# A change to a kernel

A Trainium2 kernel in Tile. Each change is traced through the code before it is run; then its result is given, and at the end why.

## The inputs

From the reference program:

~~~python
D_MODEL = 1024
BATCH = 1
SEQ = 512
DEPTH = 2
MLSTM_HEADS = 4
MLSTM_DH = 64
MLSTM_CHUNK = 64
CONV_K = 4
HGRN_HEADS = 4
HGRN_DK = 64
HGRN_DV = 64
HGRN_CHUNK = 32
SWA_Q_HEADS = 8
SWA_KV_HEADS = 2
SWA_DH = 64
WINDOW = 128
ROPE_THETA = 500000.0
ROT_DIM = SWA_DH // 4
D_FF = 4 * D_MODEL
PLE_DIM = 256
EPS = 1e-6
MLSTM_W = MLSTM_HEADS * MLSTM_DH
HGRN_KW = HGRN_HEADS * HGRN_DK
HGRN_VW = HGRN_HEADS * HGRN_DV
SWA_QW = SWA_Q_HEADS * SWA_DH
SWA_KVW = SWA_KV_HEADS * SWA_DH
MIX_W = MLSTM_W + HGRN_VW + SWA_QW
IN_SPLITS = (MLSTM_W, MLSTM_W, MLSTM_W, MLSTM_W, MLSTM_HEADS, MLSTM_HEADS,
             HGRN_KW, HGRN_KW, HGRN_VW, HGRN_VW, SWA_QW, SWA_KVW, SWA_KVW)
IN_W = 4 * MLSTM_W + 2 * MLSTM_HEADS + 2 * HGRN_KW + 2 * HGRN_VW + SWA_QW + 2 * SWA_KVW
HEAD_DIM = 64
MIX_WIDTH = D_MODEL
A_HEADS = 4
DIFF_QK_DIM = HEAD_DIM // 2
DIFF_V_DIM = HEAD_DIM
B_HEADS = 6
C_HEADS = 6
DILATED_PATTERNS = ((128, 1), (512, 4), (2048, 16))
Q_BLOCK = 128
D_FF_2 = 2816
def setup_inputs(seed=0):
    out = dict(first_inputs(seed))
    for name, value in second_inputs(seed + 1).items():
        if name != "x":
            out[name + "_2"] = value
    return out
def setup_inputs(seed=0):
    import zlib
    import numpy as np
    out = dict(_drawn_inputs(seed))
    spreads = {}
    factors = {'mlstm_conv_b': 6.907,
     'mlstm_norm_g': 3.499,
     'hgrn_lb_logits': 8.0,
     'hgrn_norm_g': 3.157,
     'swa_q_norm_g': 8.0,
     'swa_k_norm_g': 8.0,
     'swa_sinks': 5.84,
     'ple_norm_g': 7.245,
     'ple_post_norm_g': 2.716,
     'b_mod_2': 4.057,
     'g_attn_2': 8.0,
     'diff_lambda_2': 8.0,
     'subln_g_2': 36.64,
     'forget_bias_2': 30.765,
     'g_mlp_2': 8.0,
     'conv_b_2': 8.0,
     'g_final_2': 8.308}
    for name, (base, spread) in spreads.items():
        noise = np.random.default_rng([zlib.crc32(name.encode()), seed]).standard_normal(out[name].shape)
        drawn = base * np.exp(spread * noise) if base else spread * noise
        out[name] = jnp.asarray(drawn.astype(out[name].dtype))
    for name, factor in factors.items():
        out[name] = (out[name] * factor).astype(out[name].dtype)
    return out
~~~

## The kernel

This version passes the check below. Parts that the changes do not touch are left out, as marked.

~~~python
import math
from contextlib import ExitStack, contextmanager, nullcontext
import numpy as np
import concourse.bass as bass
import concourse.tile as tile
from concourse import mybir
F32 = mybir.dt.float32
F32R = mybir.dt.float32r
BF16 = mybir.dt.bfloat16
I32 = mybir.dt.int32
AF = mybir.ActivationFunctionType
ALU = mybir.AluOpType
AX = mybir.AxisListType
PSUM = bass.MemoryType.PSUM
DRAM = bass.MemoryType.DRAM
P = 128
S = 512
NT = S // P
D = 1024
NF = D // P
DEPTH = 2
EPS = 1e-6
SUB_EPS = 1e-5
PAUSES = {
# ... lines 25 to 28 left out
LAZY = (1,)
HALF_UP = (0,)
BIG = -1.0e30
HSLOT = 1024
FULL = (slice(0, S),)
HALVES = (slice(0, S // 2), slice(S // 2, S))
N_TOK1 = (256, 256, 256, 264, 256, 256, 256)
O_SWA, O_MV, O_HI, O_MO, O_HG = 0, 768, 1032, 1288, 1544
NB1 = sum(N_TOK1)
ROW1G = 256 + 256 + 64 + 64 + 8
SWA_ORDER = (0, 4, 1, 5, 2, 6, 3, 7)
N_TOK2 = (192,) * 6 + (196, 194) + (256, 256, 256)
ROW2 = 128 + 64
DFF2 = 2816
NF2 = DFF2 // P
CH2 = (6, 6, 5, 5)
def _rows(ap, shape):
    return ap.broadcast_to(shape)
class Builder:
    def __init__(self, ctx, tc, d, out, cfg=None):
# ... lines 49 to 51 left out
        pool = lambda n, **k: ctx.enter_context(tc.tile_pool(name=n, bufs=1, **k))
        self.cp, self.gp, self.wp, self.sp = pool("cp"), pool("gp"), pool("wp"), pool("sp")
# ... lines 54 to 58 left out
        xa = cp.tile([P, NF * S], F32, name="x")
# ... lines 60 to 66 left out
        self.ident = cp.tile([P, P], F32, name="ident")
        nc.gpsimd.dma_start(self.ident, d["c_ident"])
        self.ones = cp.tile([P, P], F32, name="ones")
        nc.vector.memset(self.ones, 1.0)
        self.R1 = cp.tile([P, S], F32, name="R1")
        self.rt1 = cp.tile([P, NT], F32, name="rt1")
        self.mod = [cp.tile([P, 48], F32, name=f"mod{l}") for l in range(DEPTH)]
        self.v1 = [self.load_vec(cp, "vec1", l, [P, 32], f"vec1_{l}", eng=nc.scalar) for l in range(DEPTH)]
    def pool(self, name):
        return self.tc.tile_pool(name=name, bufs=1, reuse_waits="tile")
    def slot(self, which, dt=F32):
        return self.gp.tile([P, S], dt, name="slot" + which, tag=which, bufs=16)
    @contextmanager
    def wide(self):
        old, self.banks = self.banks, ("mm", "S", "T")
        yield
        self.banks = old
    def mm(self):
        self.nmm += 1
        return self.ps(self.banks[self.nmm % len(self.banks)])
    def tmp(self):
        return self.sp.tile([P, S], F32, name="tmp", tag="tmp", bufs=4)
    def ps(self, tag, shape=(P, S), name=None):
        bufs = {'mm': 3, 'S': 2, 'T': 2, 'o': 1}[tag]
        return self.pp.tile(list(shape), F32, name=name or "ps_" + tag, tag="ps_" + tag, bufs=bufs)
    def rsqrt(self, pool, out, src, scale, eps, n, name, gp=False):
        nc = self.nc
        v = pool.tile([P, n], F32, name=name + "_v", tag="rs_v%d" % n, bufs=2)
        t = pool.tile([P, n], F32, name=name + "_t", tag="rs_t%d" % n, bufs=2)
        nc.vector.tensor_scalar(v, src, -0.5 * scale, -0.5 * eps, ALU.mult, ALU.add)
        (nc.gpsimd if gp else nc.vector).tensor_scalar(out.bitcast(I32), v.bitcast(I32), -0.5, float(0x1EF759DF), ALU.mult, ALU.add)
        for _ in range(3):
            if gp:
                nc.gpsimd.tensor_tensor(t, out, out, ALU.mult)
                nc.gpsimd.tensor_tensor(t, t, v, ALU.mult)
                nc.gpsimd.tensor_scalar(t, t, 1.5, None, ALU.add)
                nc.gpsimd.tensor_tensor(out, t, out, ALU.mult)
                continue
            nc.vector.tensor_tensor(t, out, out, ALU.mult)
            nc.vector.tensor_tensor(t, t, v, ALU.mult)
            nc.vector.scalar_tensor_tensor(out, t, 1.5, out, ALU.add, ALU.mult)
    def split(self, hi, lo, src, eng=None):
        nc = self.nc
        nc.scalar.copy(hi, src)
        nc.vector.tensor_tensor(lo, src, hi.bitcast(F32), ALU.subtract)
    def wload(self, name, idx, n, tiles=None, parts=2, ahead=True):
        nc, wp = self.nc, self.wp
        hs, step = [], n // parts
        if tiles:
            mt = [tiles() for _ in range(-(-n // S))]
        with self.tc.high_priority() if ahead else nullcontext():
            for j in range(parts):
                raw = wp.tile([P, HSLOT], F32, name="wr", tag="wr", bufs=3)[:, :step]
                nc.sync.dma_start(raw, self.d[name][idx][:, j * step:(j + 1) * step])
                if not tiles:
                    hi = wp.tile([P, HSLOT], F32R, name="wh", tag="wh", bufs=4)[:, :step]
                    lo = wp.tile([P, HSLOT], F32R, name="wl", tag="wl", bufs=4)[:, :step]
                    self.split(hi, lo, raw)
                    hs.append((hi, lo))
                    continue
                o = j * step
                while o < (j + 1) * step:
                    c = min(S - o % S, (j + 1) * step - o)
                    u = slice(o % S, o % S + c)
                    self.split(*(t[:, u] for t in mt[o // S]), raw[:, o - j * step:o - j * step + c])
                    o += c
        if not tiles:
            return lambda o, c: tuple(t[:, o % step:o % step + c] for t in hs[o // step])
        return lambda o, c: tuple(t[:, o % S:o % S + c] for t in mt[o // S])
    def mtile(self, pool):
        return (pool.tile([P, S], F32R, name="m_h", tag="m_h", bufs=self.nm),
                pool.tile([P, S], F32R, name="m_l", tag="m_l", bufs=self.nm))
    def mm3(self, out, prs):
        nc = self.nc
        n = len(prs)
        for i, (ah, al, bh, bl) in enumerate(prs):
            nc.tensor.matmul(out, ah, bh, start=i == 0, stop=False)
            nc.tensor.matmul(out, ah, bl, start=False, stop=False)
            nc.tensor.matmul(out, al, bh, start=False, stop=i == n - 1)
    def feat_group(self, w, kt, ng, act, sink, m0=0, parts=FULL):
        for sl in parts:
            for m in range(ng):
                pt = self.mm()[:, :sl.stop - sl.start]
                self.mm3(pt, [w((m * kt + k) * P, P) + (act[k][0][:, sl], act[k][1][:, sl]) for k in range(kt)])
                self.tick(3 * kt * (sl.stop - sl.start))
                self.emit(sink, m0 + m, pt, sl)
    def tok_group(self, w, kt, c, act, sink, ts=range(NT)):
        for t in ts:
            pt = self.mm()[:, :c]
            tt = slice(t * P, t * P + P)
            self.mm3(pt, [(act[k][0][:, tt], act[k][1][:, tt]) + w(k * c, c) for k in range(kt)])
            self.tick(3 * kt * c)
            self.emit(sink, t, pt)
    @contextmanager
    def held(self, left):
        self.late = []
        with self.wide():
            yield
        self.flush(left)
        late, self.late = self.late, None
        for sink, args in late:
            sink(*args)
    def emit(self, sink, *args):
        if self.late is None:
            sink(*args)
        else:
            self.late.append((sink, args))
    def start(self, steps):
        self.flush(1)
        next(steps)
        pause = PAUSES.get(self.nstart, (9000, 15000))
        self.nstart += 1
        self.pend.append([steps, 0.0, pause[0], pause[1]])
    def tick(self, work):
        if self.pend:
            self.pend[0][1] += work
            if self.pend[0][1] >= self.pend[0][2]:
                self.step()
    def step(self):
        self.pend[0][1:3] = 0.0, self.pend[0][3]
        try:
            next(self.pend[0][0])
        except StopIteration:
            self.pend.pop(0)
    def flush(self, left=0):
        while len(self.pend) > left:
            self.step()
    def norm_stats(self, xs, sl, R, rt, gp=True):
        nc = self.nc
        half = lambda tag, bufs: self.sp.tile([P, S // 2], F32, name=tag, tag=tag, bufs=bufs)
        acc = half("n_acc", 2)
        ts = range(sl.start // P, sl.stop // P)
        for i, x in enumerate(xs):
            if i == 0:
                nc.scalar.activation(acc, x[:, sl], AF.Square)
                continue
            sq = self.tmp()[:, 0:S // 2]
            nc.scalar.activation(sq, x[:, sl], AF.Square)
            nc.vector.tensor_tensor(acc, sq, acc, ALU.add)
        yield
        pt = self.ps("mm")
        for u in range(2):
            nc.tensor.matmul(pt[:, u:u + 1], acc[:, u * P:u * P + P], self.ones[:, 0:1], start=True, stop=True)
        self.rsqrt(self.sp, rt[:, ts[0]:ts[-1] + 1], pt[:, 0:2], 1.0 / D, EPS, 2, "n", gp)
        dg = half("n_dg", 1)
        for u, t in enumerate(ts):
            nc.scalar.activation(dg[:, u * P:u * P + P], self.ident, AF.Copy, scale=rt[:, t:t + 1])
        yield
        pr = self.ps("mm")
        nc.tensor.matmul(pr[:, 0:S // 2], self.ones, dg, start=True, stop=True)
        nc.scalar.copy(R[:, sl], pr[:, 0:S // 2])
    def load_vec(self, pool, name, idx, shape, tag, bufs=1, dt=F32, bc=None, eng=None):
        t = pool.tile(shape, dt, name=tag, tag=tag, bufs=bufs)
        src = self.d[name] if idx is None else self.d[name][idx]
        if bc:
            src = src.partition_broadcast(bc)
        (eng or self.nc.gpsimd).dma_start(t, src)
        return t
    def hsplit(self, act, g, sl):
        nc = self.nc
        for i in range(NF):
            h, l = act[i][0][:, sl], act[i][1][:, sl]
            nc.scalar.activation(h, self.x[i][:, sl], AF.Copy, scale=g[:, i:i + 1])
            nc.vector.scalar_tensor_tensor(l, self.x[i][:, sl], g[:, i:i + 1], h.bitcast(F32), ALU.mult, ALU.subtract)
    def pairs(self, sets):
        return [(self.slot(w, F32R), self.slot(w, F32R)) for w in sets]
    def pre_scaled(self, g, sets, R, rt, lazy=False):
        st = {}
        def half(sl):
            if not st:
                st["act"] = self.pairs(sets)
            self.hsplit(st["act"], g, sl)
            if lazy:
                yield
            yield from self.norm_stats(self.x, sl, R, rt)
        half.st = st
        return half
    def pre_normed(self, g, shift, sets):
        st, nc = {}, self.nc
        def half(sl):
            if not st:
                st["act"] = self.pairs(sets)
            yield from self.norm_stats(self.x, sl, self.R1, self.rt1)
            for i in range(NF):
                h, l = st["act"][i][0][:, sl], st["act"][i][1][:, sl]
                t = self.tmp()[:, sl]
                nc.vector.scalar_tensor_tensor(t, self.x[i][:, sl], g[:, i:i + 1], self.R1[:, sl], ALU.mult, ALU.mult)
                nc.scalar.activation(h, t, AF.Identity, bias=shift[:, i:i + 1])
                nc.vector.scalar_tensor_tensor(l, t, shift[:, i:i + 1], h.bitcast(F32), ALU.add, ALU.subtract)
        half.st = st
        return half
    def block1_consts(self, pool):
        nc, d = self.nc, self.d
        self.c_swam = self.load_vec(pool, "c_swam", None, [P, 256], "c_swam")
        self.c_lvl = self.load_vec(pool, "c_lvl", None, [P, 7 * 64], "c_lvl", dt=I32)
    def rope1(self, pool):
        nc = self.nc
        pos = pool.tile([P, NT], I32, name="pos")
        nc.gpsimd.dma_start(pos, self.d["posT"])
        inv = pool.tile([P, 8], F32, name="inv")
        nc.gpsimd.dma_start(inv, self.d["c_inv"].partition_broadcast(P))
        pf = pool.tile([P, NT], F32, name="pf")
        nc.vector.tensor_copy(pf, pos)
        ang = pool.tile([P, NT, 8], F32, name="ang")
        for t in range(NT):
            nc.vector.tensor_scalar(ang[:, t, :], inv, pf[:, t:t + 1], None, ALU.mult)
        ang2 = ang.rearrange("p t f -> p (t f)")
        k = pool.tile([P, NT * 8], F32, name="rk")
        r = pool.tile([P, NT * 8], F32, name="rr")
        magic = 1.5 * 2.0 ** 23
        nc.vector.tensor_scalar(k, ang2, 1.0 / (2 * math.pi), None, ALU.mult)
        nc.vector.tensor_scalar(k, k, magic, None, ALU.add)
        nc.vector.tensor_scalar(k, k, -magic, None, ALU.add)
        tp = 2 * math.pi
        c1 = 6.28125
        c2 = float(np.float32(np.round((tp - c1) * 2 ** 19) / 2 ** 19))
        c3 = float(np.float32(tp - c1 - c2))
        nc.vector.scalar_tensor_tensor(r, k, -c1, ang2, ALU.mult, ALU.add)
        nc.vector.scalar_tensor_tensor(r, k, -c2, r, ALU.mult, ALU.add)
        nc.vector.scalar_tensor_tensor(r, k, -c3, r, ALU.mult, ALU.add)
        lim = float(np.nextafter(np.float32(math.pi), np.float32(0)))
        rc = pool.tile([P, NT * 8], F32, name="rc")
        gt = pool.tile([P, NT * 8], F32, name="rg")
        nc.vector.tensor_scalar(rc, r, math.pi / 2, None, ALU.add)
        nc.vector.tensor_scalar(gt, rc, math.pi, None, ALU.is_gt)
        nc.vector.scalar_tensor_tensor(rc, gt, -tp, rc, ALU.mult, ALU.add)
        nc.vector.tensor_scalar(r, r, lim, -lim, ALU.min, ALU.max)
        nc.vector.tensor_scalar(rc, rc, lim, -lim, ALU.min, ALU.max)
        self.cc = pool.tile([P, NT, 16], F32, name="cc")
        self.ss = pool.tile([P, NT, 16], F32, name="ss")
        r3 = r.rearrange("p (t f) -> p t f", f=8)
        c3_ = rc.rearrange("p (t f) -> p t f", f=8)
        nc.scalar.activation(self.cc[:, :, 0:8], c3_, AF.Sin)
        nc.scalar.activation(self.ss[:, :, 8:16], r3, AF.Sin)
        nc.vector.tensor_copy(self.cc[:, :, 8:16], self.cc[:, :, 0:8])
        nc.vector.tensor_scalar(self.ss[:, :, 0:8], self.ss[:, :, 8:16], -1.0, None, ALU.mult)
    def pre_in1(self, l):
        X, _ = self.sets if l == 0 else self.sets[::-1]
        return self.pre_scaled(self.v1[l][:, 0:8], (X,) * NF, self.R1, self.rt1)
    def block1_layer(self, l, nxt):
        if l == 0:
            pre = self.pre_in1(0)
            for sl in HALVES:
                self.start(pre(sl))
        else:
            pre = self.pre1
        _, Y = self.sets
        with self.pool(f"b1m{l}") as mp:
            mid = self.pre_scaled(self.v1[l][:, 8:16], (Y,) * NF, self.R1, self.rt1, l in LAZY)
            self.mixers1(l, mp, pre.st["act"], mid)
        if self.cfg.get("stop") == ("mix1", l):
            return
        with self.pool(f"b1f{l}") as fp, self.wide():
            self.mlp1(l, fp, mid.st["act"], nxt)
        self.sets = self.sets[::-1]
    def mixers1(self, l, mp, act, nxt):
        nc = self.nc
        X, Y = self.sets
        R, rt = self.R1, self.rt1
        fv = self.load_vec(mp, "feat1", l, [P, 28], "feat1")
        fb = self.load_vec(mp, "fbias1", l, [4, 1], "fbias1")
        row = self.load_vec(mp, "row1g", l, [P, ROW1G], "row1g", bc=P)
        def bias(off, n):
            t = mp.tile([P, 264], F32, name="brow", tag="brow", bufs=2)[:, :n]
            nc.gpsimd.dma_start(t, self.d["row1"][l, off:off + n].partition_broadcast(P))
            return t
        def tok_sink(off, n, dst):
            b = bias(off, n)
            return lambda t, pt: nc.vector.scalar_tensor_tensor(dst(t), pt, rt[:, t:t + 1], b, ALU.mult, ALU.add)
        yf = {}
        def feat_sink(base):
            def sink(m, pt, sl):
                j = base + m
                if j < 4:
                    t = self.slot(Y)
                    y = t
                else:
                    t = mp.tile([P, S + 4], F32, name=f"yf{j}")
                    y = t[:, 4:S + 4]
                nc.vector.tensor_tensor(y, pt, R, ALU.mult)
                nc.scalar.activation(y, y, AF.Identity, bias=fv[:, j:j + 1])
                yf[j] = t
            return sink
        def feat(g):
            self.feat_group(self.wload("w_f1", l * 4 + g, 8 * 256), 8, 2, act, feat_sink(2 * g))
        ysw = [mp.tile([P, 768], F32, name=f"ysw{t}") for t in range(NT)]
# ... lines 353 to 366 left out
        yhi = [mp.tile([P, 256], F32, name=f"yhi{t}") for t in range(NT)]
# ... lines 368 to 371 left out
        gm = [mp.tile([P, 256], F32, name=f"gm{t}") for t in range(NT)]
        gg = [mp.tile([P, 256], F32, name=f"gg{t}") for t in range(NT)]
        yv = [mp.tile([P, 4, 66], F32, name=f"yv{t}") for t in range(NT)]
        yg = [mp.tile([P, 8], F32, name=f"yg{t}") for t in range(NT)]
        w = self.wload("w_mv1", l, 8 * 264, parts=4)
        bmv = bias(O_MV, 264)
        def mv_sink(t, pt):
            h3 = lambda ap: ap.rearrange("p (h e) -> p h e", e=64)
            nc.vector.scalar_tensor_tensor(yv[t][:, :, 0:64], h3(pt[:, 0:256]), rt[:, t:t + 1], h3(bmv[:, 0:256]),
                                           ALU.mult, ALU.add)
            nc.gpsimd.memset(yv[t][:, :, 64:66], 1.0)
            nc.vector.scalar_tensor_tensor(yg[t], pt[:, 256:264], rt[:, t:t + 1], bmv[:, 256:264], ALU.mult, ALU.add)
        self.tok_group(w, 8, 264, act, mv_sink)
# ... lines 385 to 387 left out
        sp = ctx.enter_context(self.pool(f"ml{l}"))
# ... lines 389 to 403 left out
            def gate_sink(t, pt, b=b, dst=dst, silu=silu):
                z = dst[t]
                nc.vector.scalar_tensor_tensor(z, pt, rt[:, t:t + 1], b, ALU.mult, ALU.add)
                th = self.tmp()[:, 0:256]
                nc.scalar.activation(th, z, AF.Tanh, scale=0.5)
                if silu:
                    nc.vector.scalar_tensor_tensor(th, th, 1.0, z, ALU.add, ALU.mult)
                    nc.vector.tensor_tensor(z, th, gh[:, 256:512], ALU.mult)
                else:
                    nc.vector.scalar_tensor_tensor(z, th, 1.0, gh[:, 0:256], ALU.add, ALU.mult)
# ... lines 414 to 429 left out
    def to_feat(self, which, src, tag="T"):
        nc = self.nc
        pt = self.ps(tag)
        for t in range(NT):
            nc.tensor.transpose(pt[:, t * P:t * P + P], src[t], self.ident)
        h, lo = self.slot(which, F32R), self.slot(which, F32R)
        self.split(h, lo, pt)
        return h, lo
    def swa(self, l, mp, sp, ysw, row):
# ... lines 439 to 441 left out
        gqk = sp.tile([P, 64], F32, name="gqk")
        nc.vector.tensor_tensor(gqk, gq, gk, ALU.mult)
        nc.vector.tensor_copy(gqk[:, 0:16], gk[:, 0:16])
        ssq = sp.tile([P, NT * 10], F32, name="sw_ssq")
# ... lines 446 to 451 left out
        rr = sp.tile([P, NT * 10], F32, name="sw_r")
        self.rsqrt(sp, rr, ssq, 1.0 / 64, EPS, NT * 10, "sw")
        rq8 = sp.tile([P, NT * 10], F32, name="sw_r8")
        nc.vector.tensor_scalar(rq8, rr, 0.125, None, ALU.mult)
        nq8 = sp.tile([P, NT * 10], F32, name="sw_n8")
        nc.vector.tensor_scalar(nq8, rr, -0.125, None, ALU.mult)
        nsk = sp.tile([P, 8], F32, name="sw_nsk")
        nc.vector.tensor_scalar(nsk, sinks, -1.0, None, ALU.mult)
        for t in range(NT):
# ... lines 461 to 467 left out
            a = sp.tile([P, 10, 16], F32, name="sw_a", tag="sw_a", bufs=1)
            b = sp.tile([P, 10, 16], F32, name="sw_b", tag="sw_b", bufs=1)
# ... lines 470 to 475 left out
        for f in range(5):
# ... lines 477 to 479 left out
            h = self.slot(self.sets[1]) if f < 2 else sp.tile([P, S], F32, name=f"sw_q{f}")
            nc.scalar.copy(h, pt)
            qs.append(h)
        for t in range(NT):
# ... lines 484 to 487 left out
            mx = sp.tile([P, 8], F32, name="sw_mx", tag="sw_mx", bufs=2)
            es = sp.tile([P, 8], F32, name="sw_es", tag="sw_es", bufs=2)
            den = sp.tile([P, 8], F32, name="sw_den", tag="sw_den", bufs=2)
            r8, n8 = rq8[:, t * 10:t * 10 + 8], nq8[:, t * 10:t * 10 + 8]
            po = self.ps("o")
            for j in range(8):
                f, b, c1 = j // 2, (j % 2) * 64, slice(j, j + 1)
                pt = self.ps("S")[:, :w]
                nc.tensor.matmul(pt, qs[f][b:b + 64, tt], qs[4][b:b + 64, k0:k0 + w], start=True, stop=True)
                s = sp.tile([P, 256], F32, name="sw_s", tag="sw_s", bufs=3)[:, :w]
# ... lines 498 to 505 left out
                if j % 2 == 1:
                    pT = sp.tile([P, S], F32, name="sw_pT", tag="sw_pT", bufs=2)
# ... lines 508 to 520 left out
    def hgrn(self, l, mp, yf, yhi):
        nc = self.nc
        X, Y = self.sets
        sp = mp
        if l > 0:
            lg = self.load_vec(sp, "lb1", None, [P, 4], "lb1")
            lt = sp.tile([P, 16], F32, name="lb_t")
            m_, s_, lb, olb, olbh, e_ = [lt[:, 2 * u:2 * u + 2] for u in range(5)] + [lt[:, 10:14]]
# ... lines 529 to 541 left out
        one = sp.tile([P, 1], F32, name="hg_one")
        nc.vector.memset(one, 1.0)
        q_, k_, G_, qG, kt_, eE = [], [], [], [], [], []
        for i in range(2):
# ... lines 546 to 550 left out
            G = self.slot(Y)
# ... lines 552 to 569 left out
            ee = sp.tile([P, NT], F32, name=f"hg_ee{i}")
# ... lines 571 to 582 left out
            kt = sp.tile([P, 3 * P], F32, name=f"hg_kt{i}")
            nc.scalar.copy(kt, pt[:, 0:3 * P])
            q_.append(q); k_.append(k); G_.append(G); qG.append(qg); kt_.append(kt); eE.append(ee)
        st = [[None] + [sp.tile([P, P], F32, name=f"hg_st{i}{c}") for c in range(3)] for i in range(2)]
        for c in range(3):
            for i in range(2):
                nc.gpsimd.memset(st[i][c + 1], 0.0)
                pu = self.ps("o")
                nc.tensor.matmul(pu[:, 0:P], kt_[i][:, c * P:c * P + P], yhi[c][:, i * P:i * P + P],
# ... lines 592 to 600 left out
        A = [self.slot(Y) for h in range(4)]
        Dg = [self.slot(Y) for hh in range(2)]
        for a in A:
            nc.gpsimd.memset(a, 0.0)
        for a in Dg:
            nc.gpsimd.memset(a, 0.0)
        lv = self.c_lvl.rearrange("p (l t) -> p l t", t=64)
        for lev in range(8):
# ... lines 609 to 633 left out
                pt = self.ps("S")
# ... lines 635 to 673 left out
        ssq = sp.tile([P, 16], F32, name="hg_ssq")
# ... lines 675 to 678 left out
        r = sp.tile([P, 16], F32, name="hg_r")
        self.rsqrt(sp, r, ssq, 1.0 / 64, EPS, 16, "hg")
        self.hgo = oS, r
    def hgrn_out(self, gg):
        oS, r = self.hgo
        for t in range(NT):
            for h in range(4):
                g, o = gg[t][:, h * 64:h * 64 + 64], (t % 2) * 256 + h * 64
                self.nc.vector.scalar_tensor_tensor(g, oS[t // 2][:, o:o + 64], r[:, t * 4 + h:t * 4 + h + 1], g,
                                                    ALU.mult, ALU.mult)
    def mlstm(self, l, mp, sp, yf, yv, yg, fv, fb):
        nc = self.nc
        X, Y = self.sets
# ... lines 692 to 696 left out
        one = sp.tile([4, 1], F32, name="ml_one")
        nc.vector.memset(one, 1.0)
        f, e = [sp.tile([P, S], F32, name="ml_W", tag="ml_W", bufs=2)[0:4, :] for _ in range(2)]
        a, M = [sp.tile([P, S], F32, name=n, tag=n, bufs=1)[0:4, :] for n in ("ml_P0", "ml_Md")]
# ... lines 701 to 712 left out
        md = self.dp.tile([1, 4 * S], F32, name=f"ml_md{l}")
        nc.gpsimd.dma_start(md.rearrange("o (h s) -> (o h) s", h=4), M)
        pc = self.ps("T")
        for t in range(NT):
# ... lines 717 to 719 left out
        ac = sp.tile([P, 32], F32, name="ml_ac")
        nc.vector.tensor_copy(ac, pc[:, 0:32])
        guard = sp.tile([P, 16], F32, name="ml_gd")
        nc.scalar.activation(guard, ac[:, 16:32], AF.Exp)
        cw, cb = fv[:, 8:24], fv[:, 24:28]
        cw2 = sp.tile([P, 16], F32, name="ml_cw")
        cb2 = sp.tile([P, 4], F32, name="ml_cb")
# ... lines 727 to 731 left out
        for i in (0, 2, 1, 3):
            y = yf[4 + i]
            nc.vector.memset(y[:, 0:4], 0.0)
            z = sp.tile([P, S], F32, name="ml_W", tag="ml_W", bufs=2)
# ... lines 736 to 739 left out
            th = sp.tile([P, S], F32, name="ml_W", tag="ml_W", bufs=2)
# ... lines 741 to 745 left out
        nS = sp.tile([P, NT, 4, 66], F32, name="ml_nS")
        self.mlo = nS, guard
        yield
        for h in range(4):
# ... lines 750 to 752 left out
            Mb = Mbs[h % 2]
            nc.gpsimd.dma_start(Mb, md[0, h * S:h * S + S].partition_broadcast(P))
            Md = sp.tile([P, NT, P], F32, name="ml_Md", tag="ml_Md", bufs=1)
            nc.gpsimd.affine_select(Md, Mb.rearrange("p (c t) -> p c t", t=P), [[0, NT], [1, P]], ALU.is_ge, 1.0e30,
                                    base=0, channel_multiplier=-1)
            for j in range(NT):
# ... lines 759 to 762 left out
                W = sp.tile([P, S], F32, name="ml_W", tag="ml_W", bufs=2)[:, :w]
# ... lines 764 to 767 left out
                Pj = sp.tile([P, w], F32, name=f"ml_P{j}", tag=f"ml_P{j}", bufs=1)
# ... lines 769 to 777 left out
    def mlstm_out(self, mp, sp, gm):
# ... lines 779 to 781 left out
        r = sp.tile([P, 16], F32, name="ml_r")
# ... lines 783 to 785 left out
        ssq = sp.tile([P, 16], F32, name="ml_ssq")
# ... lines 787 to 792 left out
        rs = sp.tile([P, 16], F32, name="ml_rs")
# ... lines 794 to 800 left out
    def mlp1(self, l, fp, act, nxt):
        nc, d = self.nc, self.d
        X, Y = self.sets
# ... lines 804 to 806 left out
        def up(c):
            out = []
            def sink(m, pt, sl):
                r = self.tmp()[:, sl]
                nc.scalar.activation(r, pt, AF.Relu)
                nc.vector.tensor_tensor(r, r, r, ALU.mult)
                if c == 7:
                    nc.vector.tensor_tensor(r, r, R2[:, sl], ALU.mult)
                if not sl.start:
                    out.append(self.mtile(fp))
                h, lo = out[m]
                self.split(h[:, sl], lo[:, sl], r)
# ... lines 819 to 828 left out
        yt = lambda: fp.tile([P, S], F32, name="yacc", tag="yacc", bufs=NF)
        yacc = [yt() for m in range(NF)]
        R2 = self.R1
        R = fp.tile([P, S], F32, name="g_R")
        rt = fp.tile([P, NT], F32, name="g_rt")
        pre = self.pre_scaled(vec[:, 16:24], (X,) * NF, R, rt)
        def down(c):
            def sink(m, pt, sl):
                if c == 7:
                    nc.vector.tensor_tensor(self.x[m][:, sl], self.x[m][:, sl], pt, ALU.add)
                    return
                if c == 0:
                    nc.scalar.copy(yacc[m], pt)
                else:
                    nc.vector.tensor_tensor(yacc[m], yacc[m], pt, ALU.add)
                if c == 6:
                    nc.vector.tensor_tensor(yacc[m], yacc[m], R2, ALU.mult)
                    nc.vector.tensor_tensor(self.x[m], self.x[m], yacc[m], ALU.add)
# ... lines 847 to 854 left out
        nc.scalar.activation(R2, R2, AF.Square)
        self.silu_c(fp, R2)
        for c in range(1, 8):
            up(c)
            self.mod_part(l, fp, (c - 1) * 6, c * 6)
            down(c - 1)
        pe = []
        for k in range(2):
            raw = self.tmp()
            nc.gpsimd.dma_start(raw, d["pT"][l][:, k * S:k * S + S])
            h, lo = self.mtile(fp)
            self.split(h, lo, raw)
            pe.append((h, lo))
        self.mod_part(l, fp, 42, 48)
        self.mod_done(l, fp)
        down(7)
        act, ee = pre.st["act"], yacc
# ... lines 872 to 874 left out
        def enorm(sl):
            yield from self.norm_stats(ee, sl, Re, rt)
            for m in range(NF):
                nc.vector.scalar_tensor_tensor(ee[m][:, sl], ee[m][:, sl], gh[:, m:m + 1], Re[:, sl], ALU.mult, ALU.mult)
        def gsink(m, pt, sl):
            z = self.tmp()[:, sl]
            nc.vector.tensor_tensor(z, pt, R[:, sl], ALU.mult)
            nc.scalar.activation(z, z, AF.Tanh, scale=0.5)
            nc.vector.scalar_tensor_tensor(ee[m][:, sl], z, 1.0, ee[m][:, sl], ALU.add, ALU.mult)
            nc.vector.tensor_tensor(self.x[m][:, sl], self.x[m][:, sl], ee[m][:, sl], ALU.add)
        w = self.wload("w_pp1", l, 2 * 1024)
        for sl in HALVES:
            self.feat_group(w, 2, 8, pe, lambda m, pt, sl: nc.scalar.copy(ee[m][:, sl], pt), 0, (sl,))
            self.start(enorm(sl))
        ws = [self.wload("w_pg1", l * 4 + g, 8 * 256, (lambda: self.mtile(fp)) if g >= 2 else None) for g in range(4)]
        for sl in HALVES:
            if not sl.start:
# ... lines 892 to 899 left out
    def mod_done(self, l, pool):
        nc, mod = self.nc, self.mod[l]
        vec = self.load_vec(pool, "vec2", l, [P, 64], "vec2")
        nc.vector.tensor_tensor(mod, mod, vec[:, 16:64], ALU.add)
        nc.vector.scalar_tensor_tensor(mod[:, 8:16], mod[:, 8:16], 1.0, vec[:, 0:8], ALU.add, ALU.mult)
        nc.vector.scalar_tensor_tensor(mod[:, 32:40], mod[:, 32:40], 1.0, vec[:, 8:16], ALU.add, ALU.mult)
        nc.vector.tensor_scalar(mod[:, 40:48], mod[:, 40:48], 0.5, None, ALU.mult)
    def silu_c(self, pool, after):
        nc = self.nc
        self.sc = pool.tile([P, D], F32, name="sc")
        nc.scalar.copy(self.sc[:, 0:1], after[:, 0:1])
        nc.gpsimd.dma_start(self.sc, self.d["c_row"].partition_broadcast(P))
        th = pool.tile([P, D], F32, name="sc_th", tag="wm", bufs=2)
        nc.scalar.activation(th, self.sc, AF.Tanh, scale=0.5)
        nc.vector.scalar_tensor_tensor(self.sc, th, 1.0, self.sc, ALU.add, ALU.mult)
        nc.vector.tensor_scalar(self.sc, self.sc, 0.5, None, ALU.mult)
    def mod_part(self, l, pool, j0, j1):
        nc = self.nc
        for j in range(j0, j1):
            w = pool.tile([P, D], F32, name="wm", tag="wm", bufs=2)
            nc.sync.dma_start(w, self.d["w_mod"][l][:, j * D:j * D + D])
            nc.vector.tensor_tensor_reduce(w, w, self.sc, 1.0, 0.0, ALU.mult, ALU.add, accum_out=self.mod[l][:, j:j + 1])
    def block2_consts(self, pool):
        nc = self.nc
        lv = lambda n, w: self.load_vec(pool, n, None, [P, w], n)
        self.c_caus = lv("c_caus", S)
        self.c_dil = lv("c_dil", S)
        self.ra = lv("c_ropea", NT * 64)
        self.rb = lv("c_ropeb", NT * 128)
        self.identb = pool.tile([P, P], BF16, name="identb")
        nc.scalar.copy(self.identb, self.ident)
        self.trib = pool.tile([P, P], BF16, name="trib")
        nc.scalar.copy(self.trib, self.c_caus[:, 3 * P:])
    def pre_in2(self, l):
        return self.pre_normed(self.mod[l][:, 8:16], self.mod[l][:, 0:8], ("A",) * NF)
    def block2_layer(self, l, pre, nxt):
        mid = self.pre_normed(self.mod[l][:, 32:40], self.mod[l][:, 24:32], ("A",) * 6 + ("B",) * 2)
        with self.pool(f"b2m{l}") as mp:
            self.mixers2(l, mp, pre.st["act"], mid)
        if self.cfg.get("stop") == ("mix2", l):
            return
        with self.pool(f"b2f{l}") as fp, self.wide():
            self.mlp2(l, fp, mid.st["act"], nxt)
    def rope_group(self, mp, pt, t, tab, half, nh):
        nc = self.nc
        w = nh * 2 * half
        a = mp.tile([P, 256], F32, name="rp_a", tag="rp_a", bufs=6)[:, :w]
        b = mp.tile([P, 256], F32, name="rp_b", tag="rp_b", bufs=2)[:, :w]
        hv = lambda ap: ap.rearrange("p (h e) -> p h e", e=2 * half)
        base = t * 4 * half
        bc = lambda lo, hi: tab[:, base + lo:base + hi].unsqueeze(1).broadcast_to([P, nh, hi - lo])
        p3, a3, b3 = hv(pt), hv(a), hv(b)
        nc.vector.tensor_tensor(a3, p3, bc(0, 2 * half), ALU.mult)
        nc.vector.tensor_tensor(b3[:, :, 0:half], p3[:, :, half:], bc(2 * half, 3 * half), ALU.mult)
        nc.vector.tensor_tensor(b3[:, :, half:], p3[:, :, 0:half], bc(3 * half, 4 * half), ALU.mult)
        nc.gpsimd.tensor_tensor(a, a, b, ALU.add)
        return a
    def rope_proj(self, mp, w, act, tab, half, dst):
        nc = self.nc
        a = {}
        def sink(t, pt):
            a[t] = self.rope_group(mp, pt, t, tab, half, 128 // half)
        self.tok_group(w, 8, 256, act, sink)
        for f in range(2):
            tp = self.ps("mm")
            for t in range(NT):
                nc.tensor.transpose(tp[:, t * P:t * P + P], a[t][:, f * P:f * P + P], self.ident)
            nc.scalar.copy(dst[f], tp)
    def softmax_block(self, mp, q, k, t, in1, scale, tri=False, row=None):
        nc = self.nc
        w = (t + 1) * P
        pt = self.ps("S")[:, :w]
# ... lines 972 to 975 left out
        s = mp.tile([P, S], F32, name="at_s", tag="at_s", bufs=5)[:, :w]
        st = mp.tile([P, 2], F32, name="at_st", tag="at_st", bufs=8)
# ... lines 978 to 980 left out
    def pv(self, mp, s, t, po, v):
        nc = self.nc
        w = (t + 1) * P
        tp = self.ps("T")
        for c in range(t + 1):
            nc.tensor.transpose(tp[:, c * P:c * P + P], s[:, c * P:c * P + P], self.ident)
        pT = mp.tile([P, S], F32, name="at_pT", tag="at_pT", bufs=3)[:, :w]
        nc.scalar.copy(pT, tp[:, :w])
        for c in range(t + 1):
            nc.tensor.matmul(po, pT[:, c * P:c * P + P], v(c), start=c == 0, stop=c == t)
    def mixers2(self, l, mp, act, nxt):
        nc = self.nc
        X, Y = "A", "B"
        mod = self.mod[l]
        lam_init = 0.8 - 0.6 * math.exp(-0.3 * l)
        row = self.load_vec(mp, "row2", l, [P, ROW2], "row2", bc=P)
        fb = self.load_vec(mp, "fbias2", l, [6, 1], "fbias2")
        bpair = lambda: self.pairs(Y)[0]
        qk = [self.slot(Y) for m in range(6)]
# ... lines 1000 to 1005 left out
        yc = [mp.tile([P, 390], F32, name=f"yc{t}") for t in range(NT)]
# ... lines 1007 to 1011 left out
        f = mp.tile([6, S], F32, name="fg_f")
        e = mp.tile([6, S], F32, name="fg_e")
        one = mp.tile([6, 1], F32, name="fg_one")
# ... lines 1015 to 1022 left out
        fd = self.dp.tile([1, 6 * S], F32, name=f"fg_d{l}")
        nc.gpsimd.dma_start(fd.rearrange("o (h s) -> (o h) s", h=6), f)
        for t in reversed(range(NT)):
            po = self.ps("o")
            den = mp.tile([P, 6], F32, name="at_den", tag="at_den", bufs=2)
            for h in range(6):
                fbt = mp.tile([P, S], F32, name="fg_b", tag="fg_b", bufs=3)
                w = (t + 1) * P
                nc.gpsimd.dma_start(fbt[:, :w], fd[0, h * S:h * S + w].partition_broadcast(P))
                b = (h % 2) * 64
                s, dn = self.softmax_block(mp, qk[h // 2][b:b + 64], qk[3 + h // 2][b:b + 64], t, fbt[:, :w], 0.125, True)
                nc.vector.reciprocal(den[:, h:h + 1], dn)
                self.pv(mp, s, t, po[:, h * 64:h * 64 + 64], lambda c: yc[c][:, h * 64:h * 64 + 64])
            nc.vector.tensor_tensor(yc[t][:, 0:384].rearrange("p (h e) -> p h e", e=64),
                                    po[:, 0:384].rearrange("p (h e) -> p h e", e=64),
                                    den.unsqueeze(2).broadcast_to([P, 6, 64]), ALU.mult)
        qka = [self.slot(Y) for m in range(4)]
        for g in range(2):
            w = self.wload("w_a2", l * 2 + g, 8 * 256)
            self.rope_proj(mp, w, act, self.ra, 16, qka[2 * g:2 * g + 2])
        ya = [mp.tile([P, 256], F32, name=f"ya{t}") for t in range(NT)]
        w = self.wload("w_av2", l, 8 * 256)
        self.tok_group(w, 8, 256, act, lambda t, pt: nc.scalar.copy(ya[t], pt))
        lam = mp.tile([P, 4], F32, name="lam")
        junk = mp.tile([P, 32], F32, name="lam_j")
        for u in range(2):
            nc.vector.tensor_tensor_reduce(junk, row[:, u * 64:u * 64 + 32], row[:, u * 64 + 32:u * 64 + 64], 1.0, 0.0,
                                           ALU.mult, ALU.add, accum_out=lam[:, u:u + 1])
        nc.scalar.activation(lam[:, 0:2], lam[:, 0:2], AF.Exp)
        nc.vector.scalar_tensor_tensor(lam[:, 2:3], lam[:, 1:2], -lam_init, lam[:, 0:1], ALU.add, ALU.subtract)
        gs = row[:, 128:192]
        nc.vector.tensor_scalar(gs, gs, 1.0 - lam_init, None, ALU.mult)
        for t in reversed(range(NT)):
            po = self.ps("o")
            den = mp.tile([P, 4], F32, name="df_den", tag="df_den", bufs=2)
            msk = self.c_caus[:, (3 - t) * P:]
            for h in range(4):
                qt, kt = qka[h // 2], qka[2 + h // 2]
                (s0, d0), (s1, d1) = [self.softmax_block(mp, qt[b:b + 32], kt[b:b + 32], t, msk, 32 ** -0.5, row=b)
                                      for b in ((h % 2) * 64, (h % 2) * 64 + 32)]
                nc.vector.reciprocal(den[:, h:h + 1], d0)
                c = mp.tile([P, 1], F32, name="df_c", tag="df_c", bufs=4)
                nc.vector.reciprocal(c, d1)
                nc.vector.scalar_tensor_tensor(c, c, d0, lam[:, 2:3], ALU.mult, ALU.mult)
                nc.vector.scalar_tensor_tensor(s0, s1, c, s0, ALU.mult, ALU.add)
                self.pv(mp, s0, t, po[:, h * 64:h * 64 + 64], lambda c: ya[c][:, h * 64:h * 64 + 64])
            o3 = ya[t].rearrange("p (h e) -> p h e", e=64)
            nc.vector.tensor_tensor(o3, po[:, 0:256].rearrange("p (h e) -> p h e", e=64),
                                    den.unsqueeze(2).broadcast_to([P, 4, 64]), ALU.mult)
            sq = self.tmp()[:, 0:256].rearrange("p (h e) -> p h e", e=64)
            nc.scalar.activation(sq, o3, AF.Square)
            ssq = mp.tile([P, 4], F32, name="df_ssq", tag="df_ssq", bufs=2)
            nc.vector.tensor_reduce(ssq, sq, AX.X, ALU.add)
            r = mp.tile([P, 4], F32, name="df_r", tag="df_r", bufs=2)
            self.rsqrt(mp, r, ssq, 1.0 / 64, SUB_EPS, 4, "df")
            for h in range(4):
                a = ya[t][:, h * 64:h * 64 + 64]
                nc.vector.scalar_tensor_tensor(a, a, r[:, h:h + 1], gs, ALU.mult, ALU.mult)
        qkb = [self.slot(Y) for m in range(6)]
        for g in range(3):
            w = self.wload("w_b2", l * 3 + g, 8 * 256)
            self.rope_proj(mp, w, act, self.rb, 32, qkb[2 * g:2 * g + 2])
        yb = [mp.tile([P, 384], F32, name=f"yb{t}") for t in range(NT)]
        w = self.wload("w_bv2", l, 8 * 384, parts=4)
        self.tok_group(w, 8, 384, act, lambda t, pt: nc.scalar.copy(yb[t], pt))
        sub = lambda y, i: [y[t][:, i * P:i * P + P] for t in range(NT)]
        act = [self.to_feat(X, sub(yc, i)) for i in range(3)] + [self.to_feat(X, sub(ya, i)) for i in range(2)]
        def attend(t):
            po = self.ps("o")
            den = mp.tile([P, 6], F32, name="at_den", tag="at_den", bufs=2)
            for h in range(6):
                b = (h % 2) * 64
                s, dn = self.softmax_block(mp, qkb[h // 2][b:b + 64], qkb[3 + h // 2][b:b + 64], t,
                                           self.c_dil[:, (3 - t) * P:], 0.125)
                nc.vector.reciprocal(den[:, h:h + 1], dn)
                self.pv(mp, s, t, po[:, h * 64:h * 64 + 64], lambda c: yb[c][:, h * 64:h * 64 + 64])
                self.tick(3000)
            nc.vector.tensor_tensor(yo[t].rearrange("p (h e) -> p h e", e=64),
                                    po[:, 0:384].rearrange("p (h e) -> p h e", e=64),
                                    den.unsqueeze(2).broadcast_to([P, 6, 64]), ALU.mult)
        yo = [self.slot(X)[:, 0:384] for t in range(NT)]
        wo = None
        def sink(m, pt, sl):
            nc.vector.scalar_tensor_tensor(self.x[m][:, sl], pt, mod[:, 16 + m:17 + m], self.x[m][:, sl],
                                           ALU.mult, ALU.add)
        for sl in HALVES:
            ts = range(sl.start // P, sl.stop // P)
            for t in ts:
                attend(t)
            if wo is None:
                for g in range(4):
                    self.feat_group(self.wload("w_oa2", l * 4 + g, 5 * 256), 5, 2, act, sink, 2 * g)
                wo = self.wload("w_ob2", l, 3 * 1024, parts=3)
                aa = [(self.slot(Y, F32R), self.slot(Y, F32R)) for _ in range(3)]
            for i in range(3):
                pt = self.ps("T")[:, 0:S // 2]
                for u, t in enumerate(ts):
                    nc.tensor.transpose(pt[:, u * P:u * P + P], yo[t][:, i * P:i * P + P], self.ident)
                self.split(aa[i][0][:, sl], aa[i][1][:, sl], pt)
            self.feat_group(wo, 3, 8, aa, sink, 0, (sl,))
            self.start(nxt(sl))
    def mlp2(self, l, fp, act, nxt):
        nc = self.nc
        mod = self.mod[l]
        self.nm = 12
        cv = self.load_vec(fp, "conv2", l, [P, 4 * NF2], "conv2")
        acts = {}
        offs = np.cumsum((0,) + CH2)
        chunk = [c for c in range(len(CH2)) for _ in range(CH2[c])]
        def up1(j, w, parts):
            cw = cv[:, 4 * j:4 * j + 4]
            gp = fp.tile([P, S + 2], F32, name="c_g", tag="c_g", bufs=2)
            z = self.tmp()
            h, lo = self.mtile(fp)
            nc.gpsimd.memset(gp[:, 0:2], 0.0)
            def sink(m, pt, sl):
                a, b = sl.start, sl.stop
                zz = z[:, sl]
                if m == 0:
                    nc.scalar.copy(gp[:, a + 2:b + 2], pt)
                    nc.vector.tensor_scalar(zz, gp[:, a:b], cw[:, 0:1], cw[:, 3:4], ALU.mult, ALU.add)
                    nc.vector.scalar_tensor_tensor(zz, gp[:, a + 1:b + 1], cw[:, 1:2], zz, ALU.mult, ALU.add)
                    nc.vector.scalar_tensor_tensor(zz, gp[:, a + 2:b + 2], cw[:, 2:3], zz, ALU.mult, ALU.add)
                    th = self.tmp()[:, sl]
                    nc.scalar.activation(th, zz, AF.Tanh, scale=0.5)
                    nc.vector.scalar_tensor_tensor(zz, th, 1.0, zz, ALU.add, ALU.mult)
                else:
                    nc.vector.tensor_tensor(zz, zz, pt, ALU.mult)
                    self.split(h[:, sl], lo[:, sl], zz)
            for sl in parts:
                yield lambda: self.feat_group(w, 8, 2, act, sink, 0, (sl,))
            acts.setdefault(chunk[j], []).append((h, lo))
        NH = 3
        bpair = lambda: self.pairs("B")[0]
        def up(c):
            js = range(offs[c], offs[c + 1])
            if c == 0:
                two = [up1(j, self.wload("w_up2", l * NF2 + j, 8 * 256, bpair if j == 2 else None), HALVES) for j in js[:NH]]
                for left, sl in zip((1, 0), HALVES):
                    self.flush(left)
                    for u in two:
                        next(u)()
                for u in two:
                    next(u, None)
                js = js[NH:]
            for j in js:
                for u in up1(j, self.wload("w_up2", l * NF2 + j, 8 * 256), FULL):
                    u()
        def down(c):
            def sink(m, pt, sl):
                nc.vector.scalar_tensor_tensor(self.x[m][:, sl], pt, mod[:, 40 + m:41 + m], self.x[m][:, sl],
                                               ALU.mult, ALU.add)
            kt = CH2[c]
            ld = lambda g: self.wload(f"w_dn2_{kt}", l * CH2.count(kt) * 4 + (c % 2) * 4 + g, kt * 256,
                                      (lambda: self.mtile(fp)) if c == 3 and g >= 2 else None)
            if c < 3:
                for g in range(4):
                    self.feat_group(ld(g), kt, 2, acts[c], sink, 2 * g)
                return
            ws = [ld(g) for g in range(4)]
            for sl in HALVES:
                for g in range(4):
                    self.feat_group(ws[g], kt, 2, acts[c], sink, 2 * g, (sl,))
                if nxt:
                    self.start(nxt(sl))
        up(0)
        for c in range(1, 4):
            up(c)
            down(c - 1)
        down(3)
        if l == DEPTH - 1:
            self.flush()
    def final(self):
        nc = self.nc
        g = self.load_vec(self.cp, "gfin", None, [P, 8], "gfin")
        def half(sl):
            last = sl.stop == S
            yield from self.norm_stats(self.x, sl, self.R1, self.rt1, gp=not last)
            cut = lambda a: a.rearrange("p (f s) -> p f s", s=S)
            for i in range(0, NF, 2):
                o = self.slot("A")
                for u in range(2):
                    w = slice(u * S // 2, (u + 1) * S // 2)
                    nc.vector.scalar_tensor_tensor(o[:, w], self.x[i + u][:, sl], g[:, i + u:i + u + 1], self.R1[:, sl],
                                                   ALU.mult, ALU.mult)
                    if i == NF - 2:
                        nc.sync.dma_start(self.out[:, (i + u) * S + sl.start:(i + u) * S + sl.stop], o[:, w])
                if i < NF - 2:
                    nc.sync.dma_start(cut(self.out[:, i * S:(i + 2) * S])[:, :, sl], o.rearrange("p (f s) -> p f s", s=S // 2))
        return half
    def dump(self):
        for i in range(NF):
            self.nc.sync.dma_start(self.out[:, i * S:(i + 1) * S], self.x[i])
def build(tc, d, out, cfg=None):
    with ExitStack() as ctx:
        b = Builder(ctx, tc, d, out, cfg)
        cfg = cfg or {}
        l1, l2 = cfg.get("l1", [0, 1]), cfg.get("l2", [0, 1])
        fin = None if cfg.get("nofinal") else b.final()
        pre = b.pre_in2(l2[0]) if l2 else None
        with b.pool("b1c") as pool:
            b.c1 = pool
            b.block1_consts(pool)
            for l in l1:
                if l == l1[-1]:
                    nxt = pre or fin
                else:
                    nxt = b.pre1 = b.pre_in1(l + 1)
                b.block1_layer(l, nxt)
        with b.pool("b2c") as pool:
            if l2:
# ... lines 1234 to 1241 left out
def _grp(w, widths, kind):
    K, N = w.shape
    out, o = [], 0
    for c in widths:
        g = w[:, o:o + c].reshape(K // P, P, c).transpose(1, 0, 2)
        if kind == "f":
            g = g.reshape(P, K // P, c // P, P).transpose(0, 2, 1, 3)
        out.append(g.reshape(P, -1))
        o += c
    assert o == N
    return out
def _feat(v):
    return v.reshape(-1, P).T
def pack(inp):
# ... lines 1256 to 1303 left out
    n2 = {n: [] for n in ("w_c2", "w_cv2", "w_b2", "w_bv2", "w_a2", "w_av2", "w_oa2", "w_ob2", "w_up2", "w_dn2_6",
                          "w_dn2_5", "row2", "conv2")}
    for l in range(DEPTH):
        w = a["w_in_2"][l]
# ... lines 1308 to 1315 left out
        n2["w_ob2"] += _grp(wo[256:640], (1024,), "f")
        ug = a["w_up_2"][l].reshape(D, 2, NF2, P)[:, ::-1].transpose(0, 2, 1, 3).reshape(D, -1)
        n2["w_up2"] += _grp(ug, (256,) * NF2, "f")
        o = 0
        for kc_ in CH2:
            n2[f"w_dn2_{kc_}"] += _grp(a["w_down_2"][l][o * P:(o + kc_) * P], (256,) * 4, "f")
            o += kc_
        n2["row2"].append(cat(a["diff_lambda_2"][l].reshape(-1), a["subln_g_2"][l]))
        n2["conv2"].append(np.concatenate([a["conv_w_2"][l], a["conv_b_2"][l][None]]).reshape(4, NF2, P)
                           .transpose(2, 1, 0).reshape(P, -1))
    for n, v in n2.items():
# ... lines 1327 to 1353 left out
def kernel(**inputs):
    import concourse.bacc as bacc
    from concourse.bass_utils import run_bass_kernel_spmd
    arrays = pack(inputs)
    nc = bacc.Bacc("TRN2", target_bir_lowering=False, num_devices=1)
    d = {k: nc.dram_tensor(k, v.shape, mybir.dt.from_np(v.dtype), kind="ExternalInput").ap() for k, v in arrays.items()}
    out = nc.dram_tensor("outT", (P, NF * S), F32, kind="ExternalOutput").ap()
    with tile.TileContext(nc, schedule_with_timeline_sim=True) as tc:
        build(tc, d, out)
    r = run_bass_kernel_spmd(nc, [arrays], core_ids=[0])
    o = r.results[0]["outT"].reshape(P, NF, S).transpose(2, 1, 0).reshape(1, S, D)
    return np.ascontiguousarray(o)
~~~

## The check

Each version is built for the chip and then run in the instruction-level simulator with its race detector on. The run must end, and the outputs must be finite and agree with the reference within bounds. A version can fail by a data race, a semaphore race, a deadlock, NaN or inf, wrong values, a read of memory that it has not written, or a refusal by the build. The simulator fills memory that was never written with NaN and refuses most reads of bytes that still belong to an earlier tile. Tile gives a tile its slot at its first write; tiles of one tag take their slots in the order in which the code first writes them, while other ready work may be reordered; a deadlock over slots is found when the kernel is built. The race detector takes semaphore waits and drains, with what follows from them, as order. Queue order serves between TensorE's matmuls and transposes, except in the row-tile case below; on another engine it does not order a compute instruction's write after an earlier compute instruction's read, whatever the distance. It also counts as data races, when nothing orders them, two engines on one PSUM bank and 32-partition quadrant, reads included; two matmuls from different row tiles of one tiling mode into one bank and quadrant; and two Pool instructions in which different Q7 cores both read or both write the same 16 partitions, the cores being counted from each operand's start partition. A wait on an engine's compute instruction covers its earlier compute instructions. Most reads of SBUF or PSUM bytes last written under another tensor's name are refused, padding included.

## Change 1, to the kernel above

~~~diff
--- before.py
+++ after.py
@@ -208,7 +208,7 @@
         for u in range(2):
             nc.tensor.matmul(pt[:, u:u + 1], acc[:, u * P:u * P + P], self.ones[:, 0:1], start=True, stop=True)
         self.rsqrt(self.sp, rt[:, ts[0]:ts[-1] + 1], pt[:, 0:2], 1.0 / D, EPS, 2, "n", gp)
-        dg = half("n_dg", 1)
+        dg = self.sp.tile([P, S // 2 + 32], F32, name="n_dg", tag="n_dg", bufs=1)
         for u, t in enumerate(ts):
             nc.scalar.activation(dg[:, u * P:u * P + P], self.ident, AF.Copy, scale=rt[:, t:t + 1])
         yield
@@ -1125,7 +1125,8 @@
         nc = self.nc
         mod = self.mod[l]
         self.nm = 12
-        cv = self.load_vec(fp, "conv2", l, [P, 4 * NF2], "conv2")
+        cv = fp.tile([P, 4 * NF2 + 24], F32, name="conv2")[:, 0:4 * NF2]
+        nc.gpsimd.dma_start(cv, self.d["conv2"][l])
         acts = {}
         offs = np.cumsum((0,) + CH2)
         chunk = [c for c in range(len(CH2)) for _ in range(CH2[c])]
~~~

### Trace

1. The diff, hunk by hunk.
- Hunk 1, `norm_stats`: `dg` changes from `half("n_dg", 1)`, shape [128, 256] fp32, to a tile of shape [128, 288] in pool `sp`, tag `n_dg`, bufs 1. It is not sliced. It touches the `activation` writes, the matmul into `pr` (tag `ps_mm`) and, through it, `R[:, sl]`.
- Hunk 2, `mlp2`: `cv` changes from `load_vec(fp, "conv2", l, [P, 88], "conv2")` to a [128, 112] tile in pool `fp`, sliced `[:, 0:88]`, loaded by `nc.gpsimd.dma_start(cv, self.d["conv2"][l])`.

2. Hunk 1, the writes of `dg`. `S // 2 + 32` = 256 + 32 = 288 columns, 1152 bytes per partition against 1024 before. The only writer is `nc.scalar.activation(dg[:, u * P:u * P + P], self.ident, AF.Copy, scale=rt[:, t:t + 1])`. For `sl` = 0:256, `ts` = range(0, 2): u = 0 writes columns 0:128 with `rt[:, 0:1]`, and u = 1 writes 128:256 with `rt[:, 1:2]`. For `sl` = 256:512, `ts` = range(2, 4): again columns 0:128 and 128:256. Columns 256:288 have no writer on any call.

3. Hunk 1, the read of `dg`. The line is `nc.tensor.matmul(pr[:, 0:S // 2], self.ones, dg, start=True, stop=True)`. The operand is `dg` whole, with no slice. Is `dg` a 256-column view after the change? The new line ends at `bufs=1)`, and no `[:, 0:S // 2]` follows it, unlike hunk 2. The moving operand is therefore [128, 288].

4. The shapes of that matmul. The Trainium skill, TensorE: Matmul & The Clock Gate, states that a matmul computes the transposed stationary operand times the moving operand, with one output column per moving column. Here `self.ones` is [K=128, M=128] and `dg` is [K=128, N=288], so the product is [128, 288]. The destination `pr[:, 0:256]` is [128, 256]. In the passing code N was 256 and both sides agreed. Is 288 itself over a limit? 288 fp32 values are 1152 bytes, inside one 2 KiB bank and under the 512-column maximum, so size is not the fault. The fault is the mismatch: 288 streamed columns and an output pattern naming 256. This instruction does not describe a valid matmul.

5. When that instruction is first met. `block1_layer(0, ...)` calls `self.start(pre(sl))` for both halves. `pre_scaled.half` runs `yield from self.norm_stats(self.x, sl, R, rt)`. The first `next` stops at the first `yield`. The second `start` calls `self.flush(1)`, which does nothing with one entry pending. Later `tick` or `flush` calls step the generator past the second `yield`, where the matmul is emitted. That happens while the kernel is traced inside `TileContext`, before any simulation. Every `norm_stats` call, from `pre_normed`, `enorm` and `final` as well, emits the same mismatched matmul.

6. The fault behind the mismatch. If the instruction did reach the simulator, TensorE would read columns 256:288 of `dg`, bytes 1024 to 1151 of the slot. By step 2 nothing writes them under the name `n_dg` on the first call. On later calls the single slot passes to a new tile of the tag, and those bytes again have no writer. That read of unwritten memory is certain on every schedule, but only at run time.

7. Hunk 2, shapes and writer. `NF2` = 2816 / 128 = 22, so `4 * NF2` = 88 and the tile has 112 columns, 448 bytes per partition. `pack` builds `conv2` as `.reshape(4, NF2, P).transpose(2, 1, 0).reshape(P, -1)`, which is [128, 88]. The DMA destination is the slice [128, 88], fp32 to fp32, with contiguous rows of 352 bytes. The queue is GpSimd, as `load_vec` chose with `eng=None`. Source and destination match.

8. Hunk 2, readers. `cw = cv[:, 4 * j:4 * j + 4]`: j = 0 reads 0:4, j = 1 reads 4:8, j = 11 reads 44:48, and j = 21, the last since `offs[4]` = 6 + 6 + 5 + 5 = 22, reads 84:88. All lie inside the DMA's 88 columns, and the padding 88:112 has no reader. The tile is the only one of its name in `fp`, which is opened anew for each layer, so the dropped `tag=` brings no slot sharing. Tile orders the VectorE reads after the DMA through the tile's write.

9. Space. Growth is 128 bytes per partition in `sp` and 96 in `fp`. The pool totals depend on lines left out of `__init__` and `build`, so no sum can be formed; an overflow would also stop the build.

10. Weighing. Hunk 2 closes on its slice `[:, 0:4 * NF2]`. Hunk 1 leaves two faults on the same line. The operand mismatch, 288 columns against 256, exists when the instruction is emitted, so it ranks first. The read of unwritten columns 256:288 comes second and matters only if the build accepts the shapes. The forecast is a refusal by the build at the matmul in `norm_stats`.

Verdict before the run: the build refuses it (chance of passing: 2 in 100).

### Result

The version was refused by the build.

~~~text
AssertionError: matmul output free dimension mismatch: expected 288 (rhs free dimension), but got 256
  line 193, in flush: self.step()
  line 188, in step: next(self.pend[0][0])
  line 241, in half: yield from self.norm_stats(self.x, sl, R, rt)
  line 216, in norm_stats: nc.tensor.matmul(pr[:, 0:S // 2], self.ones, dg, start=True, stop=True)
~~~

## Trying a fix

Steps 3 and 4 already found this fault: the message's 288 is the column count of `dg` as the unsliced moving operand, and its 256 is `pr[:, 0:S // 2]`. A repair can give the matmul a 256-column view while the tile keeps its 288 columns, as `cv` does in `mlp2`.

~~~diff
--- before.py
+++ after.py
@@ -209,5 +209,5 @@
             nc.tensor.matmul(pt[:, u:u + 1], acc[:, u * P:u * P + P], self.ones[:, 0:1], start=True, stop=True)
         self.rsqrt(self.sp, rt[:, ts[0]:ts[-1] + 1], pt[:, 0:2], 1.0 / D, EPS, 2, "n", gp)
-        dg = self.sp.tile([P, S // 2 + 32], F32, name="n_dg", tag="n_dg", bufs=1)
+        dg = self.sp.tile([P, S // 2 + 32], F32, name="n_dg", tag="n_dg", bufs=1)[:, 0:S // 2]
         for u, t in enumerate(ts):
             nc.scalar.activation(dg[:, u * P:u * P + P], self.ident, AF.Copy, scale=rt[:, t:t + 1])
~~~

The slice makes `dg` a 256-column view, so the matmul's two sides agree, and the padding columns 256:288, which nothing writes, lose their only reader. Both `activation` writes still cover 0:128 and 128:256. The remaining risk is space: 128 bytes more per partition in `sp` and 96 in `fp`, against pool totals that rest partly on left-out lines. The refused build stopped before showing whether they fit, so some doubt stays, but the growth is small. Chance of passing: 85 in 100.

The patched version passed the check.

The run confirms that the build accepts the sliced operand and that both widened tiles, 128 bytes more per partition in `sp` and 96 in `fp`, fit together; the patched version was not run on a chip. The patch cures the fault, adds no order and gives up no part of the change. The widened `conv2` tile passed only together with hunk 1, so no run tested it alone.

## Why change 1 failed

The rule comes from the message: a matmul's output must have the free dimension of its `rhs`, the moving operand (FP8 DoubleRow, which streams 2 moving elements per output column, apart). It is an assertion made when the instruction is emitted, so what the extra columns hold does not come into it. Before the change `half("n_dg", 1)` protected the line, since it made the whole of `dg` as wide as `pr[:, 0:S // 2]`. The read of unwritten columns in step 6 was not run in the failing version.

On a chip. The build refuses this version, so no program exists and nothing reaches a chip.

The trace in hindsight. The forecast was right. Step 4 decided it. Step 5 placed the failure at trace time, which the traceback through `flush`, `step`, `half` and `norm_stats` confirms; which call of `flush` stepped the generator is not shown, and may lie in left-out lines. Step 6 stays not run, since the build stopped first. Step 9 left space open for want of the pool totals; the patched version keeps both widened tiles, so they fit. That pass also agrees with steps 7 and 8 on `cv` in the simulator.

To carry over. When a tile is padded wider than its data, check every line that passes the tile whole, without a slice; for a matmul's moving operand, compare its column count with the output slice and with the columns actually written.
